# A change to a kernel

A Trainium2 kernel in raw Bass. Each change is traced through the code before it is run; then its result is given, and at the end why.

## The reference

~~~python
import jax, jax.numpy as jnp
from jax import lax
import numpy as np
D_MODEL = 1024
BATCH = 1
SEQ = 512
DEPTH = 1
DEC_BATCH = 8
DEC_SEQ = 8
PAST_LEN = 4096
PAGE_SIZE = 128
CONV_WIDTH = 3
CONV_DIM = D_MODEL
GLA_HEADS = 4
GLA_DK = D_MODEL // 2 // GLA_HEADS
GLA_DV = D_MODEL // GLA_HEADS
GLA_RANK = 16
GLA_TAU = 16.0
GLA_CHUNK = 16
D_FF = 2816
EPS = 1e-6
IN_SIZES = (CONV_DIM, CONV_DIM, CONV_DIM,
            GLA_HEADS * GLA_DK, GLA_HEADS * GLA_DK, GLA_HEADS * GLA_DV, GLA_HEADS * GLA_DV, GLA_RANK,
            D_MODEL, D_MODEL)
IN_COLS = sum(IN_SIZES)
kernel_name = "hybrid_conv_gla_convffn_step"
def rmsnorm(x, g):
    x32 = x.astype(jnp.float32)
    y = x32 * lax.rsqrt(jnp.mean(x32 * x32, axis=-1, keepdims=True) + EPS)
    return (y * g.astype(jnp.float32)).astype(x.dtype)
def causal_dwconv(u, buf, w, b):
    T = u.shape[1]
    ext = jnp.concatenate([buf.astype(u.dtype), u], axis=1)
    y = b + sum(w[j] * ext[:, j:j + T] for j in range(CONV_WIDTH))
    return y, ext[:, -(CONV_WIDTH - 1):]
def gla_recurrence(q, k, v, log_a, s0):
    B, T = q.shape[:2]
    L = GLA_CHUNK
    n = -(-T // L)
    pad = n * L - T
    def prep(t):
        t = jnp.pad(t, ((0, 0), (0, pad), (0, 0), (0, 0)))
        return t.reshape(B, n, L, t.shape[2], t.shape[3]).transpose(1, 0, 3, 2, 4)
    qc, kc, vc, ac = prep(q), prep(k), prep(v), prep(log_a)
    mask = jnp.tril(jnp.ones((L, L), dtype=bool))[None, None, :, :, None]
    def step(S, inp):
        qi, ki, vi, ai = inp
        qi = qi.astype(jnp.float32); ki = ki.astype(jnp.float32); vi = vi.astype(jnp.float32)
        bcum = jnp.cumsum(ai.astype(jnp.float32), axis=2)
        diff = bcum[:, :, :, None, :] - bcum[:, :, None, :, :]
        decay = jnp.exp(jnp.where(mask, diff, -jnp.inf))
        scores = jnp.einsum('bhtd,bhsd,bhtsd->bhts', qi, ki, decay)
        intra = jnp.einsum('bhts,bhsv->bhtv', scores, vi)
        inter = jnp.einsum('bhtd,bhdv->bhtv', qi * jnp.exp(bcum), S)
        b_last = bcum[:, :, -1:, :]
        S_new = jnp.exp(b_last[:, :, 0, :])[..., None] * S + jnp.einsum(
            'bhsd,bhsv->bhdv', ki * jnp.exp(b_last - bcum), vi)
        return S_new, intra + inter
    S_fin, o = lax.scan(step, s0.astype(jnp.float32), (qc, kc, vc, ac))
    o = o.transpose(1, 0, 3, 2, 4).reshape(B, n * L, GLA_HEADS, GLA_DV)[:, :T]
    return o, S_fin
def layer(x, c, conv_buf, gla_state, ffn_buf,
          w_ada, b_ada, norm_pre1, norm_post1, norm_pre2, norm_post2,
          w_in, conv_w, conv_b, w_a2, b_a, gla_norm, w_out,
          w_up, ffn_conv_w, ffn_conv_b, w_down):
    Bn, T = x.shape[:2]
    mod = jax.nn.silu(c) @ w_ada + b_ada
    sh1, sc1, g1, sh2, sc2, g2 = jnp.split(mod, 6, axis=-1)
    h = rmsnorm(x, norm_pre1) * (1 + sc1[:, None]) + sh1[:, None]
    proj = h @ w_in
    split_idx = [int(s) for s in np.cumsum(IN_SIZES)[:-1]]
    bg, cg, ua, q, k, v, r, lr, ga, gb = jnp.split(proj, split_idx, axis=-1)
    conv_out, conv_buf_new = causal_dwconv(cg * ua, conv_buf, conv_w, conv_b)
    y_a = bg * conv_out
    q = q.reshape(Bn, T, GLA_HEADS, GLA_DK) * (GLA_DK ** -0.5)
    k = k.reshape(Bn, T, GLA_HEADS, GLA_DK)
    v = v.reshape(Bn, T, GLA_HEADS, GLA_DV)
    log_a = jax.nn.log_sigmoid((lr @ w_a2 + b_a).astype(jnp.float32)) / GLA_TAU
    log_a = log_a.reshape(Bn, T, GLA_HEADS, GLA_DK)
    o, gla_state_new = gla_recurrence(q, k, v, log_a, gla_state)
    o = rmsnorm(o.astype(x.dtype), gla_norm)
    y_b = o.reshape(Bn, T, GLA_HEADS * GLA_DV) * jax.nn.silu(r)
    merged = jax.nn.sigmoid(ga) * y_a + jax.nn.sigmoid(gb) * y_b
    x = x + g1[:, None] * rmsnorm(merged @ w_out, norm_post1)
    h2 = rmsnorm(x, norm_pre2) * (1 + sc2[:, None]) + sh2[:, None]
    a, gt = jnp.split(h2 @ w_up, 2, axis=-1)
    a_conv, ffn_buf_new = causal_dwconv(a, ffn_buf, ffn_conv_w, ffn_conv_b)
    f = (jax.nn.gelu(a_conv) * gt) @ w_down
    x = x + g2[:, None] * rmsnorm(f, norm_post2)
    return x, conv_buf_new, gla_state_new.astype(gla_state.dtype), ffn_buf_new
def setup_inputs(seed: int = 0) -> dict:
    key = jax.random.key(seed)
    ks = jax.random.split(key, 32)
    nrm = jax.random.normal
    f32 = jnp.float32
    d = D_MODEL
    hk = GLA_HEADS * GLA_DK
    return {
        "x_prompt": nrm(ks[0], (BATCH, SEQ, d), f32),
        "x_sample": nrm(ks[1], (DEC_BATCH, DEC_SEQ, d), f32),
        "c_prompt": nrm(ks[2], (BATCH, d), f32),
        "c_sample": nrm(ks[3], (DEC_BATCH, d), f32),
        "state_conv_mix": nrm(ks[4], (DEPTH, DEC_BATCH, CONV_WIDTH - 1, CONV_DIM), f32),
        "state_gla": 0.3 * nrm(ks[5], (DEPTH, DEC_BATCH, GLA_HEADS, GLA_DK, GLA_DV), f32),
        "state_conv_ffn": nrm(ks[6], (DEPTH, DEC_BATCH, CONV_WIDTH - 1, D_FF), f32),
        "w_ada": 0.5 * d ** -0.5 * nrm(ks[7], (DEPTH, d, 6 * d), f32),
        "b_ada": 0.01 * nrm(ks[8], (DEPTH, 6 * d), f32),
        "norm_pre1": 1.0 + 0.1 * nrm(ks[9], (DEPTH, d), f32),
        "norm_post1": 1.0 + 0.1 * nrm(ks[10], (DEPTH, d), f32),
        "norm_pre2": 1.0 + 0.1 * nrm(ks[11], (DEPTH, d), f32),
        "norm_post2": 1.0 + 0.1 * nrm(ks[12], (DEPTH, d), f32),
        "w_in": d ** -0.5 * nrm(ks[13], (DEPTH, d, IN_COLS), f32),
        "conv_w": CONV_WIDTH ** -0.5 * nrm(ks[14], (DEPTH, CONV_WIDTH, CONV_DIM), f32),
        "conv_b": 0.01 * nrm(ks[15], (DEPTH, CONV_DIM), f32),
        "w_a2": GLA_RANK ** -0.5 * nrm(ks[16], (DEPTH, GLA_RANK, hk), f32),
        "b_a": 0.1 * nrm(ks[17], (DEPTH, hk), f32),
        "gla_norm": 1.0 + 0.1 * nrm(ks[18], (DEPTH, GLA_HEADS, GLA_DV), f32),
        "w_out": d ** -0.5 * nrm(ks[19], (DEPTH, d, d), f32),
        "w_up": d ** -0.5 * nrm(ks[20], (DEPTH, d, 2 * D_FF), f32),
        "ffn_conv_w": CONV_WIDTH ** -0.5 * nrm(ks[21], (DEPTH, CONV_WIDTH, D_FF), f32),
        "ffn_conv_b": 0.01 * nrm(ks[22], (DEPTH, D_FF), f32),
        "w_down": D_FF ** -0.5 * nrm(ks[23], (DEPTH, D_FF, d), f32),
    }
def reference(x_prompt, x_sample, c_prompt, c_sample, state_conv_mix, state_gla, state_conv_ffn,
              w_ada, b_ada, norm_pre1, norm_post1, norm_pre2, norm_post2,
              w_in, conv_w, conv_b, w_a2, b_a, gla_norm, w_out,
              w_up, ffn_conv_w, ffn_conv_b, w_down):
    xp, xs = x_prompt, x_sample
    pc, pg, pf, sc, sg, sf = [], [], [], [], [], []
    for l in range(DEPTH):
        weights = (w_ada[l], b_ada[l], norm_pre1[l], norm_post1[l], norm_pre2[l], norm_post2[l],
                   w_in[l], conv_w[l], conv_b[l], w_a2[l], b_a[l], gla_norm[l], w_out[l],
                   w_up[l], ffn_conv_w[l], ffn_conv_b[l], w_down[l])
        zc = jnp.zeros((xp.shape[0], CONV_WIDTH - 1, CONV_DIM), xp.dtype)
        zg = jnp.zeros((xp.shape[0], GLA_HEADS, GLA_DK, GLA_DV), state_gla.dtype)
        zf = jnp.zeros((xp.shape[0], CONV_WIDTH - 1, D_FF), xp.dtype)
        xp, c1, g1, f1 = layer(xp, c_prompt, zc, zg, zf, *weights)
        xs, c2, g2, f2 = layer(xs, c_sample, state_conv_mix[l], state_gla[l], state_conv_ffn[l], *weights)
        pc.append(c1); pg.append(g1); pf.append(f1)
        sc.append(c2); sg.append(g2); sf.append(f2)
    return (xp, xs,
            jnp.stack(pc), jnp.stack(pg), jnp.stack(pf),
            jnp.stack(sc), jnp.stack(sg), jnp.stack(sf))
_drawn_inputs = setup_inputs
def setup_inputs(seed=0):
    import zlib
    import numpy as np
    out = dict(_drawn_inputs(seed))
    spreads = {}
    factors = {'conv_b': 45.381, 'gla_norm': 3.847, 'ffn_conv_b': 22.245}
    for name, (base, spread) in spreads.items():
        noise = np.random.default_rng([zlib.crc32(name.encode()), seed]).standard_normal(out[name].shape)
        drawn = base * np.exp(spread * noise) if base else spread * noise
        out[name] = __import__('jax').numpy.asarray(drawn.astype(out[name].dtype))
    for name, factor in factors.items():
        out[name] = (out[name] * factor).astype(out[name].dtype)
    return out
~~~

## The kernel

This version passes the check below. Parts that the changes do not touch are left out, as marked.

~~~python
import numpy as np
import concourse.bass as bass
from concourse import mybir
F32 = mybir.dt.float32
F32R = mybir.dt.float32r
I32 = mybir.dt.int32
ALU = mybir.AluOpType
ACT = mybir.ActivationFunctionType
P = 128
D = 1024
KT = D // P
SEQ = 512
NS, TS = 8, 8
T = SEQ + NS * TS
HALF = T // 2
TT = 5
ROWS = [P, P, P, P, NS * TS]
HEADS, DK, DV = 4, 128, 256
RANK = 16
FF = 2816
FT = FF // P
# ... lines 22 to 24 left out
EXT = 2 + SEQ + NS * (2 + TS)
# ... lines 26 to 28 left out
IN_Q, IN_K, IN_V = 3 * D, 3 * D + HEADS * DK, 3 * D + 2 * HEADS * DK
# ... lines 30 to 33 left out
TILE_K, TILE_Q, TILE_V = 0, HEADS, 2 * HEADS
TILE_C1 = TILE_V + 8
TILE_C2 = TILE_C1 + 4 * KT
TILE_WO = TILE_C2 + 2 * KT
# ... lines 38 to 42 left out
MIXED = (0, 1, 2, 4, 3)
# ... lines 44 to 50 left out
def layer_program(nc, a):
    base = 1152
    at = base
    def place(name, shape, dtype=F32, offset=None):
# ... lines 55 to 59 left out
        return nc.alloc_sbuf_tensor_at(name, shape, dtype, offset=offset)
    raw = [place(f"raw{i}", [P, 1024]) for i in range(2)]
    w_hi = [place(f"w_hi{i}", [P, 1024], F32R) for i in range(4)]
    w_lo = [place(f"w_lo{i}", [P, 1024], F32R) for i in range(4)]
    x_at = at
    x_tok = place("x_tok", [P, TT, D])
    v_tok = place("v_tok", [P, TT, D], offset=x_at)
    h_at = at
    h_hi = place("h_hi", [P, KT, T], F32R)
    h_lo = place("h_lo", [P, KT, T], F32R)
    g_at = at
    at += 106496
    ada_first = place("ada_first", [P, KT, 2 * D], offset=g_at)
# ... lines 73 to 75 left out
    suf = place("suf", [P, HEADS, T], offset=g_at + 27648)
# ... lines 77 to 81 left out
    h32 = place("h32", [P, KT, T], offset=g_at + 69632)
# ... lines 83 to 90 left out
    rows_ada0 = place("rows_ada0", [P, 512], offset=g_at + 96256)
# ... lines 92 to 121 left out
    rows_mix = place("rows_mix", [P, P], offset=t_at + 1536)
    rows_ff0 = place("rows_ff0", [P, 3, P], offset=t_at + 2048)
    w_lr = place("w_lr", [P, KT, 32], offset=t_at + 3584)
    w_a2 = place("w_a2", [P, HEADS * DK], offset=t_at + 4608)
    lr = place("lr", [P, HALF], offset=t_at + 6656)
# ... lines 127 to 130 left out
    prm = place("prm", [P, 124])
# ... lines 132 to 134 left out
    c_wide = place("c_wide", [P, KT, 32])
    fold_sum = place("fold_sum", [P, 64], offset=g_at + 66560)
    fold_all = place("fold_all", [P, 9])
    mix0 = place("mix0", [P, 16, KT])
    ff0 = place("ff0", [P, 16, FT])
    mod = place("mod", [P, 48, 9])
    ident = place("ident", [P, P])
    mask = place("mask", [P, 7, 64])
    own = place("own", [P, 7, 2])
    mul1 = place("mul1", [P, KT, 9])
# ... lines 145 to 158 left out
    bank = [nc.alloc_psum_tensor(f"pair{i}", [P, 2, 512], F32) for i in range(4)]
    def one_bank(b):
        return bank[b // 2][:, b % 2, :]
    B_ADA, PRE1, POST1, PRE2, POST2, CW, CB, B_A, GN = 0, 48, 56, 64, 72, 80, 104, 112, 116
    FW, FB = 0, 66
    sems = {}
    def S(name):
        if name not in sems:
            sems[name] = nc.alloc_semaphore(name)
        return sems[name]
    w_in, w_up, w_down, w_out, w_ada = (a[n][0] for n in ("w_in", "w_up", "w_down", "w_out", "w_ada"))
    def in_cols(c0):
        return w_in[:, c0:c0 + P].rearrange("(k p) c -> p k c", p=P)
    def spread(v, n):
        if len(v.shape) == 2:
            return v.rearrange("p (m o) -> p m o", o=1).to_broadcast([v.shape[0], v.shape[1], n])
        return v.rearrange("p k (m o) -> p k m o", o=1).to_broadcast([v.shape[0], v.shape[1], v.shape[2], n])
# ... lines 176 to 184 left out
    def halves(buf):
        return buf.rearrange("p (a t) -> p a t", a=2)
    def out2(pair):
        return bank[pair][:, :, 0:HALF]
    def conv_pieces(pair, buf, first, s_step, s_skip):
        s_at = first + SEQ
        smp = buf[:, s_at:s_at + NS * s_step].rearrange("p (s w) -> p s w", w=s_step)[:, :, s_skip:s_skip + TS]
        return [
            (bank[pair][:, 0, 0:HALF], buf[:, first:first + HALF], 0, HALF),
            (bank[pair][:, 1, 0:SEQ - HALF], buf[:, first + HALF:first + SEQ], HALF, SEQ),
            (bank[pair][:, 1, SEQ - HALF:HALF].rearrange("p (s w) -> p s w", w=TS), smp, SEQ, T),
        ]
    def piece(buf, lo, hi):
        v = buf[:, lo:hi]
        return v.rearrange("p (s w) -> p s w", w=TS) if lo == SEQ else v
    def c1_pair(j, i):
# ... lines 201 to 213 stand in the diff
        landed_at.append((raw_name(n), so_far[raw_name(n)]))
# ... lines 215 to 222 stand in the diff
    def wo_pair(t):
        return (2 * t + 2) % 3
    def w_pair(n):
        slot = n % 4
        if TILE_WO <= n < TILE_UP:
            slot = WO_SLOT[n - TILE_WO]
            if slot is None:
                return wo_own[n - TILE_WO]
        return w_hi[slot], w_lo[slot]
# ... lines 232 to 255 left out
    def qd_exp(act, lv):
        B = LEVELS[lv]
# ... lines 258 to 266 left out
        act.activation(dst, src, ACT.Exp, scale=TAU_INV).then_inc(S("qd_exp"), 1)
# ... lines 268 to 322 left out
    def tails(dve, dst, name):
        dve.tensor_copy(dst[:, 0:2], ext[:, SEQ:SEQ + 2]).then_inc(S(name), 1)
        last = ext[:, S0E:EXT].rearrange("p (s w) -> p s w", w=TS + 2)[:, :, TS:TS + 2]
        dve.tensor_copy(dst[:, 2:18].rearrange("p (s w) -> p s w", w=2), last).then_inc(S(name), 1)
    def dve_level(dve, lv):
        B = LEVELS[lv]
        if B:
# ... lines 330 to 343 left out
            def side(buf, s, last=False):
# ... lines 345 to 354 left out
    def take_item(dve, i):
        lv, chunks = items[i]
        B = LEVELS[lv]
        src = one_bank(7)
# ... lines 359 to 403 left out
    def h2_views(t):
        m = ROWS[t]
        src = bank[3][:, :, :].rearrange("p a (k t) -> p (a k) t", t=P)[:, :, 0:m]
        dst = h2_32[:, :, 0:m]
        if t // 4 == 0:
            mul, add = (v.to_broadcast([P, KT, P]) for v in (mul2[:, :, 0:1], mod[:, 24:32, 0:1]))
        else:
            src = src.rearrange("p k (s t) -> p k s t", t=TS)
            dst = dst.rearrange("p k (s t) -> p k s t", t=TS)
            mul, add = (spread(v, TS) for v in (mul2[:, :, 1:9], mod[:, 24:32, 1:9]))
        return src, dst, mul, add
    def h2_scale(dve, x):
        src, dst, mul, _ = h2_views(MIXED[x])
# ... lines 417 to 421 left out
    def h2_shift(dve, x):
        _, dst, _, add = h2_views(MIXED[x])
# ... lines 424 to 431 left out
    with nc.Block() as block:
        @block.sync
        def _(sp):
            def load_raw(n, src):
                if raw_free(n) > 0:
                    sp.wait_ge(S("w_lo_done"), raw_free(n))
                dst = raw_tile(n)[:, :]
                if len(src.shape) == 3:
                    dst = dst.rearrange("p (k c) -> p k c", k=src.shape[1])
                if in_blocks(n) == 1:
                    sp.dma_start(dst, src).then_inc(S(raw_name(n)), 16)
                else:
                    for i in range(KT):
                        sp.dma_start(dst[:, i, :], src[:, i, :]).then_inc(S(raw_name(n)), 16)
# ... lines 446 to 449 left out
            def load_ada(x):
                if x >= 4:
                    sp.wait_ge(S("ada_mm"), (x - 4) // 2 + 1)
                c0 = 2 * D + 512 * (x // 4)
                sp.dma_start(k2(ada_raw[x % 4]), ada_v[x % 4, :, :, c0:c0 + 512]).then_inc(S(f"ada_raw_in{x % 4}"), 16)
            for t in (0, 1, NCH, 3, 2):
                src = a["x_sample"].rearrange("b t d -> (b t) d") if t == NCH else a["x_prompt"][0, P * t:P * t + P, :]
                sp.dma_start(x_tok[0:ROWS[t], t, :], src).then_inc(S(f"x_in{t}"), 16)
            small = []
            r = 0
            for name in ("b_ada", "norm_pre1", "norm_post1", "norm_pre2", "norm_post2"):
                n = a[name].shape[1] // P
# ... lines 462 to 464 left out
            small.append((rows[r + 24:r + 32, :], a["conv_b"].rearrange("o (j p) -> (o j) p", p=P)))
            small.append((rows[r + 32:r + 36, :], a["b_a"].rearrange("o (j p) -> (o j) p", p=P)))
            small.append((rows[r + 36:r + 44, :], a["gla_norm"][0].rearrange("h (j p) -> (h j) p", p=P)))
            small.append((rows_ffn[0:66, :], a["ffn_conv_w"][0].rearrange("w (j p) -> (w j) p", p=P)))
            small.append((rows_ffn[66:88, :], a["ffn_conv_b"].rearrange("o (j p) -> (o j) p", p=P)))
            small.append((rows_mix[:, :], a["state_conv_mix"][0].rearrange("s w (j p) -> (s w j) p", p=P)))
            ffr = a["state_conv_ffn"][0].rearrange("s w (j p) -> (s w j) p", p=P)
# ... lines 472 to 493 stand in the diff
                load_raw(TILE_V + n, v_w[n % 4, :, :, 512 * (n // 4):512 * (n // 4) + 512])
                if n < 2:
                    load_c1(TILE_C1 + 2 + n)
                elif n < 6:
                    load_ada(n - 2)
            def load_c2(n):
                load_raw(TILE_C2 + n, in_cols((IN_R, IN_GB)[n % 2] + P * (n // 2)))
            for n in (TILE_C1, TILE_C1 + 1):
                load_c1(n)
            for i in range(4, 4 * KT):
                load_c1(TILE_C1 + i)
# ... lines 505 to 572 left out
        def _(pool):
            pool.memset(ident[:, :], 0.0).then_inc(S("p_set"), 1)
# ... lines 575 to 589 left out
            pool.affine_select(out=sides, in_=sides, compare_op=ALU.is_ge, fill=0.0, base=0,
                               pattern=[[-72, 2], [-32, 2], [-2 * TS, 2]], channel_multiplier=1).then_inc(S("p_sel"), 1)
            pool.wait_ge(S("p_sel"), 8)
            pool.affine_select(out=sides, in_=sides, compare_op=ALU.is_ge, fill=0.0, base=TS - 1,
                               pattern=[[72, 2], [32, 2], [2 * TS, 2]], channel_multiplier=-1).then_inc(S("p_sel"), 1)
            pool.wait_ge(S("p_sel"), 9)
            pool.tensor_tensor(own[:, 4:6, :], own[:, 0:2, :], own[:, 2:4, :], ALU.add).then_inc(S("p_sel"), 1)
            pool.wait_ge(S("p_sel"), 10)
            pool.tensor_tensor(own[:, 6, :], own[:, 4, :], own[:, 5, :], ALU.add).then_inc(S("consts"), 1)
            def low(n, hi, lo, done):
                pool.wait_ge(S("w_hi_done"), done)
# ... lines 601 to 608 stand in the diff
                    low(r, w_hi[r][:, :], w_lo[r][:, :], g * 4 + (r + 1))
            with pool.Fori(TILE_C1 // 4, TILE_C2 // 4) as g:
                for r in range(4):
                    low(TILE_C1 + r, w_hi[r][:, :], w_lo[r][:, :], g * 4 + (r + 1))
            for r in range(4):
                low(TILE_C2 + r, w_hi[r][:, :], w_lo[r][:, :], TILE_C2 + r + 1)
            pool.wait_ge(S("decayed"), 2)
            pool.memset(q_own[:, :], 0.0).then_inc(S("p_set"), 1)
            pool.wait_ge(S("p_set"), 6)
            pool.wait_ge(S("back"), KT)
            for h in range(HEADS):
# ... lines 620 to 625 left out
                pool.tensor_tensor(k_own[:, :, :], k_tok[:, NCH, :].rearrange("p (o d) -> p o d", o=1)
                                   .to_broadcast([P, 2, DK]), spread(own[:, 6, :], DK), ALU.mult).then_inc(S("k_own"), 1)
                pool.tensor_copy(q_own[:, :].rearrange("p (s w) -> p s w", w=32 + TS)[:, :, 0:TS],
                                 q[:, h, SEQ:T].rearrange("p (s w) -> p s w", w=TS)).then_inc(S("q_own"), 1)
                for r in range(4 if h < HEADS - 1 else KT):
                    n = TILE_C2 + 4 * h + 4 + r
                    hi, lo = w_pair(n)
                    if n == TILE_WO + 1:
                        pool.wait_ge(S("w_lo_done"), TILE_WO)
# ... lines 635 to 641 left out
        def _(act):
            def high(n, turn=0):
                if isinstance(turn, int):
                    n, turn = n + 4 * turn, 0
                if n >= TILES:
                    return
                name, count = raw_landed(n)
                act.wait_ge(S(name), turn * 32 + count)
                dst = w_pair(n)[0][:, :]
                if not TILE_WO <= n < TILE_UP:
                    if n >= 4:
                        act.wait_ge(S("ring_free"), turn * 4 + (freed(n) - 4))
                elif WO_SLOT[n - TILE_WO] is not None:
                    act.wait_ge(S("ring_free"), TILE_C2 + 4 * (HEADS - 1) + WO_SLOT[n - TILE_WO] + 1)
                elif n == TILE_WO + 1:
                    act.wait_ge(S("w_lo_done"), TILE_WO - 1)
                elif n == TILE_WO + 5:
                    act.wait_ge(S("os_mm"), HEADS)
                    act.wait_ge(S("state_stored"), 16 * HEADS)
                    act.wait_ge(S("s_stored2"), 64)
                act.activation(dst, raw_tile(n)[:, :], ACT.Copy).then_inc(S("w_hi_done"), 1)
# ... lines 663 to 667 left out
            for x, t in enumerate((0, NCH, 2)):
                n = ROWS[t]
# ... lines 670 to 672 left out
                act.activation(sq0[0:n, :], x_tok[0:n, t, :], ACT.Square, accum_out=st_x[0:n, 0, t:t + 1]) \
                   .then_inc(S("x_sq"), 1)
            act.wait_ge(S("x_sq"), 3)
            act.wait_ge(S("x_sq_odd"), 2)
            for n, t, w in ((P, 0, NCH), (NS * TS, NCH, 1)):
                act.activation(st_x[0:n, 1, t:t + w], st_x[0:n, 0, t:t + w], ACT.Sqrt, bias=eps[0:n, :],
                               scale=1.0 / D).then_inc(S("x_root"), 1)
# ... lines 680 to 702 stand in the diff
                high(n + 3)
                dst = (k if n < 4 else q)[:, n % 4, :]
# ... lines 705 to 713 stand in the diff
                    act.wait_ge(S("h_lo_done"), KT)
                    act.activation(h_smp_hl[:, :, 0:64], h_hi[:, :, SEQ:T].bitcast(F32), ACT.Copy).then_inc(S("stacked"), 1)
                    act.activation(h_smp_hl[:, :, 64:P], h_lo[:, :, SEQ:T].bitcast(F32), ACT.Copy).then_inc(S("stacked"), 1)
            act.wait_ge(S("z_abs"), 4)
            act.activation(suf[:, :, :], suf[:, :, :], ACT.Exp, scale=-1.0).then_inc(S("z_abs"), 1)
            act.wait_ge(S("z_abs"), 5)
            act.activation(suf[:, :, :], suf[:, :, :], ACT.Ln, bias=one[:, :]).then_inc(S("z_abs"), 1)
            for n in range(TILE_V, TILE_C1):
                high(n + 3)
                if n % 4 == 3:
                    for t in range(TT):
# ... lines 725 to 727 left out
                        else:
                            act.wait_ge(S("ring_free"), n + 1)
                        src, cols = one_bank(V_BANK[c][t]), slice(512 * c, 512 * c + 512)
                        if t == NCH:
                            act.activation(v_tok[0:m, t, cols], src[64:P, :], ACT.Copy).then_inc(S("v_done"), 1)
                            act.activation(v_tok[64:P, t, cols], src[0:m, :], ACT.Copy).then_inc(S("v_done"), 1)
                        else:
                            act.activation(v_tok[:, t, cols], src[:, :], ACT.Copy).then_inc(S("v_done"), 1)
            for j in range(KT):
                n = TILE_C1 + 4 * j
                high(n + 3)
                act.wait_ge(S("ring_free"), n + 1)
# ... lines 740 to 764 left out
            for h in range(HEADS):
                n = TILE_C2 + 4 * h
                last = h == HEADS - 1
# ... lines 768 to 902 left out
        def _(dve):
            dve.wait_ge(S("c_sig"), 1)
            dve.tensor_tensor(c_t[:, :].rearrange("p (j s) -> p s j", j=KT),
                              one_bank(2)[:, 0:72].rearrange("p (s j) -> p s j", j=KT),
                              c_sig[:, :].rearrange("p (s j) -> p s j", j=KT), ALU.mult).then_inc(S("c_split"), 1)
            c_view = c_t[:, :].rearrange("p (j s) -> p j s", j=KT)
            dve.wait_ge(S("c_split"), 1)
            dve.tensor_copy(c_wide[:, :, 0:9], c_view).then_inc(S("c_split"), 1)
            dve.memset(c_wide[:, :, 9:32], 0.0).then_inc(S("c_split"), 1)
            dve.wait_ge(S("consts"), 1)
            dve.tensor_tensor(fold_sum[:, :], ident[:, 0:64], ident[:, 64:P], ALU.add).then_inc(S("c_split"), 1)
            dve.wait_ge(S("c_split"), 4)
            dve.tensor_tensor(fold_all[:, :], fold_sum[:, 0:9], fold_sum[:, 32:41], ALU.add).then_inc(S("c_split"), 1)
            for t in range(1, TT, 2):
# ... lines 917 to 919 left out
                dve.scalar_tensor_tensor(sq1[:, :], x_tok[:, t, :], 1.0, x_tok[:, t, :], ALU.mult, ALU.mult,
                                         accum_out=st_x[:, 0, t:t + 1]).then_inc(S("x_sq_odd"), 1)
            for n, t, w in ((P, 0, NCH), (NS * TS, NCH, 1)):
                dve.wait_ge(S("x_root"), t // NCH + 1)
                dve.reciprocal(st_x[0:n, 2, t:t + w], st_x[0:n, 1, t:t + w]).then_inc(S("rstd"), 1)
            dve.wait_ge(S("rstd"), 2)
            for t in range(TT):
                n = ROWS[t]
                dve.tensor_scalar(x_tok[0:n, t, :], x_tok[0:n, t, :], st_x[0:n, 2, t:t + 1], None, ALU.mult) \
                   .then_inc(S("xn_done"), 1)
# ... lines 930 to 972 stand in the diff
                dve.tensor_scalar(halves(pre[:, h, :]), out2(3), prm[:, B_A + h:B_A + h + 1], 0.0, ALU.add, ALU.min) \
                   .then_inc(S("z_min"), 1)
            dve.memset(score[:, :, :], 0.0).then_inc(S("zeroed"), 1)
            dve.wait_ge(S("z_abs"), 6)
            dve.wait_ge(S("z_min"), 4)
            dve.tensor_tensor(pre[:, :, :], pre[:, :, :], suf[:, :, :], ALU.subtract).then_inc(S("z_min"), 1)
            dve.wait_ge(S("z_min"), 5)
            dve.memset(suf[:, :, :], 0.0).then_inc(S("level_set"), 1)
            dve.memset(ext[:, 0:2], 0.0).then_inc(S("zeroed"), 1)
            for c in range(2):
                dve.wait_ge(S("v_done"), 6 * (c + 1))
                v_smp = v_tok[:, NCH, 512 * c:512 * c + 512]
                dve.tensor_tensor(v_smp, v_smp, one_bank(V_BANK[c][NCH])[:, :], ALU.add).then_inc(S("v_summed"), 1)
# ... lines 986 to 988 left out
            for j in range(KT):
# ... lines 990 to 996 left out
                dve.tensor_copy(hist, mix0[:, :, j].rearrange("p (s w) -> p s w", w=2)).then_inc(S("hist"), 1)
# ... lines 998 to 1194 left out
            for t in range(TT):
# ... lines 1196 to 1199 left out
                dve.tensor_tensor(y_half[0:m, t, :], y_half[0:m, t, :], gate2[0:m, g, 0:512], ALU.mult).then_inc(S("fin_a"), 1)
            for x, t in enumerate(LAST):
                m, g = ROWS[t], t // 4
                y_last = one_bank((TT + t) % 8)[0:m, :]
                last = buf_fin[0:m, x % 2, :]
                if t == NCH:
                    dve.wait_ge(S("smp_low"), 2)
                    dve.tensor_tensor(smp_low[:, 1, :], y_last, smp_low[:, 1, :], ALU.add).then_inc(S("smp_low"), 1)
# ... lines 1208 to 1212 left out
                dve.tensor_tensor(last, y_last, gate2[0:m, g, 512:1024], ALU.mult).then_inc(S("fin_a"), 1)
# ... lines 1214 to 1217 left out
                for half, scaled in enumerate((y_half[0:m, t, :], last)):
                    y = x_tok[0:m, t, 512 * half:512 * half + 512]
                    dve.scalar_tensor_tensor(y, scaled, st_f[0:m, 0, t:t + 1], y, ALU.mult, ALU.add).then_inc(S("y_out"), 1)
        @block.tensor
        def _(pe):
            pe.wait_ge(S("consts"), 1)
            pe.wait_ge(S("c_in"), 32)
# ... lines 1225 to 1278 stand in the diff
                        ins = pe.matmul(one_bank(6)[rows, 0:HALF], w_lr[:, x, :], h32[:, x, HALF * half:HALF * half + HALF],
# ... lines 1280 to 1300 stand in the diff
                    for w, x, p in ((hi, x_hi, 0), (hi, x_lo, 1), (lo, x_hi, 2)):
                        for half in token_halves:
                            ins = pe.matmul(bank[pair][:, half, 0:HALF], w[:, i, :],
                                            x[:, i, HALF * half:HALF * half + HALF],
# ... lines 1305 to 1334 stand in the diff
                wh, wl = k2(w_hi[n % 4]), k2(w_lo[n % 4])
                for t in tiles:
                    m = ROWS[t]
                    if smp is not None and t == NCH:
                        dst = one_bank(banks[t])
                        first_i, last_i = smp[:, 2 * g, :], smp[:, 2 * g + 1, :]
                        pe.matmul(dst, first_i, wh[:, 0, :], start=first, stop=False)
                        pe.matmul(dst[0:64, :], first_i[:, 0:64], wl[:, 0, :], start=False, stop=False)
                        pe.matmul(dst[0:64, :], last_i[:, 0:64], wl[:, 1, :], start=False, stop=False)
                        ins = pe.matmul(dst, last_i, wh[:, 1, :], start=False, stop=last)
# ... lines 1345 to 1354 left out
            for n in range(8):
                c = n // 4
                pe.wait_ge(S("w_lo_done"), TILE_V + n + 1)
                if n == 0:
                    pe.wait_ge(S("kq_done"), 7)
                    pe.wait_ge(S("z_min"), 4)
# ... lines 1361 to 1369 left out
            def score_item(i):
                lv, chunks = items[i]
                B = LEVELS[lv]
# ... lines 1373 to 1383 left out
                for c in chunks:
                    w = ROWS[c]
                    for h in range(HEADS):
                        wide = max(B, 16) if B else 32
                        for g in range(w // 32):
# ... lines 1389 to 1391 left out
                            else:
# ... lines 1393 to 1395 left out
                                first = (h * T + P * c) // 2 if B < 8 else (h * SEQ + P * c) // 2
# ... lines 1397 to 1496 left out
            def sample_deltas(h):
# ... lines 1498 to 1500 left out
                for u in range(2):
                    for s in range(4):
                        side = slice(64 * (s % 2) + 32 * (s // 2), 64 * (s % 2) + 32 * (s // 2) + 32)
# ... lines 1504 to 1626 left out
            def ftails_to_rows():
                pe.wait_ge(S("ftail_done"), 2 * FT)
                for i in range(4):
                    lo, m = ((P * i, (P, P, 96)[i]) if i < 3 else (0, 44))
# ... lines 1631 to 1680 left out
    for name, shape in _OUTS:
# ... lines 1682 to 1685 left out
~~~

## The check

Each version is built for the chip and then run in the instruction-level simulator with its race detector on. The run must end, and the outputs must be finite and agree with the reference within bounds. A version can fail by a data race, a semaphore race, a deadlock, NaN or inf, wrong values, a read of memory that it has not written, or a refusal by the build. The simulator fills memory that was never written with NaN and refuses most reads of bytes that still belong to an earlier tile. The race detector takes semaphore waits and drains, with what follows from them, as order. Queue order serves between TensorE's matmuls and transposes, except in the row-tile case below; on another engine it does not order a compute instruction's write after an earlier compute instruction's read, whatever the distance. It also counts as data races, when nothing orders them, two engines on one PSUM bank and 32-partition quadrant, reads included; two matmuls from different row tiles of one tiling mode into one bank and quadrant; and two Pool instructions in which different Q7 cores both read or both write the same 16 partitions, the cores being counted from each operand's start partition. A wait on an engine's compute instruction covers its earlier compute instructions. Most reads of SBUF or PSUM bytes last written under another tensor's name are refused, padding included.

## Change 1, to the kernel above

~~~diff
--- before.py
+++ after.py
@@ -201,13 +201,13 @@
         return (4 * j + i) % 3
     ada_raw = [raw_c[i] for i in (0, 1, 4, 5)]
     def raw_tile(n):
-        if TILE_C1 <= n < TILE_WO and n % 4 > 1:
+        if n == 2 or TILE_C1 <= n < TILE_WO and n % 4 > 1:
             return raw_c[n % 4]
         return raw[n % 2]
     def in_blocks(n):
-        return KT if n < TILE_V or TILE_C1 <= n < TILE_WO else 1
+        return KT if 3 <= n < TILE_V or TILE_C1 <= n < TILE_WO else 1
     def raw_name(n):
-        return f"raw_c_in{n % 4}" if TILE_C1 <= n < TILE_WO and n % 4 > 1 else f"raw_in{n % 2}"
+        return f"raw_c_in{n % 4}" if n == 2 or TILE_C1 <= n < TILE_WO and n % 4 > 1 else f"raw_in{n % 2}"
     landed_at, so_far = [], {}
     for n in range(TILES):
         so_far[raw_name(n)] = so_far.setdefault(raw_name(n), 0) + 16 * in_blocks(n)
@@ -215,8 +215,8 @@
     def raw_landed(n):
         return landed_at[n]
     def raw_free(n):
-        if n < 2 or TILE_C1 + 2 <= n < TILE_C1 + 4:
-            return 0
+        if n < 3 or TILE_C1 + 2 <= n < TILE_C1 + 4:
+            return 0 if n < 3 else 3
         return n - 3 if TILE_C1 + 4 <= n < TILE_WO + 2 else n - 1
     def m_row(j):
         return j % 2 * HEADS + j // 2
@@ -472,22 +472,31 @@
             for i in range(3):
                 n = min(P, 352 - P * i)
                 small.append((rows_ff0[0:n, i, :], ffr[P * i:P * i + n, :]))
+            def load_ada_first(i, half):
+                src = w_ada[P * i:P * i + P, 0:2 * D].rearrange("p (s h c) -> p s h c", s=2, h=2)
+                dst = ada_first[:, i, :].rearrange("p (s h c) -> p s h c", s=2, h=2)
+                sp.dma_start(dst[:, :, half, :], src[:, :, half, :]).then_inc(S(f"ada_in{4 * half + i // 2}"), 16)
             for i in range(KT):
-                sp.dma_start(ada_first[:, i, :], w_ada[P * i:P * i + P, 0:2 * D]).then_inc(S(f"ada_in{i}"), 16)
+                load_ada_first(i, 0)
                 for dst, src in small[3 * i:3 * i + 3]:
                     sp.dma_start(dst, src).then_inc(S("rows_in"), 16)
             load_raw(TILE_K, in_cols(IN_K))
             sp.dma_start(w_lr[:, :, 0:RANK], w_in[:, IN_LR:IN_LR + RANK].rearrange("(k p) c -> p k c", p=P)) \
               .then_inc(S("lr_in"), 16)
+            load_ada_first(0, 1)
             load_raw(TILE_K + 1, in_cols(IN_K + DK))
+            for i in (1, 2):
+                load_ada_first(i, 1)
+            load_raw(TILE_K + 2, in_cols(IN_K + 2 * DK))
+            for i in range(3, KT):
+                load_ada_first(i, 1)
             sp.wait_ge(S("lr_zero"), 2)
             for g in range(4):
                 sp.dma_start(w_a2[32 * g:32 * g + RANK, :], a["w_a2"][0]).then_inc(S("a2_in"), 16)
-            for h in range(2, HEADS):
-                load_raw(TILE_K + h, in_cols(IN_K + h * DK))
+            load_raw(TILE_K + 3, in_cols(IN_K + 3 * DK))
             for h in range(HEADS):
                 load_raw(TILE_Q + h, in_cols(IN_Q + h * DK))
-            sp.wait_ge(S("back0"), 1)
+            sp.wait_ge(S("back0"), 2)
             sp.wait_ge(S("x_sq"), 3)
             v_w = w_in[:, IN_V:IN_V + D].rearrange("(g k p) c -> g p k c", p=P, k=2)
             for n in range(8):
@@ -601,8 +610,7 @@
                 pool.tensor_tensor(lo, raw_tile(n)[:, :], hi.bitcast(F32), ALU.subtract).then_inc(S("w_lo_done"), 1)
             pool.memset(w_lr[:, :, RANK:32], 0.0).then_inc(S("lr_zero"), 1)
             pool.memset(w_a2[:, :], 0.0).then_inc(S("lr_zero"), 1)
-            pool.wait_ge(S("w_lo_done"), 2)
-            for n in (2, 3):
+            for n in range(4):
                 low(n, w_hi[n][:, :], w_lo[n][:, :], n + 1)
             with pool.Fori(1, TILE_C1 // 4) as g:
                 for r in range(4):
@@ -680,23 +688,30 @@
             for t in range(TT):
                 n = ROWS[t]
                 act.wait_ge(S("x_tr"), t + 1)
-                src = bank[2 + t % 2][:, :, :].rearrange("p a (k t) -> p (a k) t", t=P)[:, :, 0:n]
+                src = bank[1 + t % 2][:, :, :].rearrange("p a (k t) -> p (a k) t", t=P)[:, :, 0:n]
                 act.activation(h32[:, :, P * t:P * t + n], src, ACT.Copy).then_inc(S("x_ch"), 1)
-            act.wait_ge(S("ada0_mm"), 1)
-            act.activation(rows_ada0[:, :], one_bank(0)[:, :], ACT.Copy).then_inc(S("rows0_done"), 1)
-            high(0)
-            act.wait_ge(S("h_smp"), 2)
-            for i in range(KT):
-                if i < 4:
-                    act.wait_ge(S("h32_done"), i + 1)
+            def h_high(i):
+                if i % 4 == 0:
+                    act.wait_ge(S("h32_act"), i // 4 + 1)
+                    act.wait_ge(S("h_smp"), i // 2 + 2)
                 else:
-                    act.activation(h32[:, i, 0:SEQ], h32[:, i, 0:SEQ], ACT.Identity, bias=mod[:, i, 0:1],
-                                   scale=mul1[:, i, 0:1]).then_inc(S("h32_act"), 1)
-                    act.wait_ge(S("h32_act"), i - 3)
+                    act.wait_ge(S("h32_done"), 3 * (i // 4) + i % 4)
                 act.activation(h_hi[:, i, :], h32[:, i, :], ACT.Copy).then_inc(S("h_hi_done"), 1)
-                if i == 3:
+            for half in range(2):
+                act.wait_ge(S("ada0_mm"), half + 1)
+                act.activation(rows_ada0[:, 0:256], one_bank(7)[:, 0:256], ACT.Copy).then_inc(S("rows0_done"), 1)
+                i = 4 * half
+                act.wait_ge(S("mul1_done"), 3 * (half + 1))
+                act.activation(h32[:, i, 0:SEQ], h32[:, i, 0:SEQ], ACT.Identity, bias=mod[:, i, 0:1],
+                               scale=mul1[:, i, 0:1]).then_inc(S("h32_act"), 1)
+                h_high(i)
+                if half == 0:
+                    high(0)
+                for x in range(1, 4):
+                    h_high(i + x)
+                if half == 0:
                     high(1)
-            high(2)
+                    high(2)
             act.wait_ge(S("lr_mm"), 1)
             act.activation(lr[:, :], one_bank(6)[:, 0:HALF], ACT.Copy).then_inc(S("lr_done"), 1)
             for n in range(8):
@@ -705,9 +720,10 @@
                 act.wait_ge(S("ring_free"), n + 1)
                 act.activation(halves(dst), out2(n % 3), ACT.Copy, scale=1.0 if n < 4 else DK ** -0.5) \
                    .then_inc(S("kq_done"), 1)
-                if n < 4:
-                    act.wait_ge(S("z_mm"), n + 1)
-                    act.activation(halves(suf[:, n, :]), out2(3), ACT.Abs, bias=prm[:, B_A + n:B_A + n + 1]) \
+                if 2 <= n < 6:
+                    z = n - 2
+                    act.wait_ge(S("z_mm"), z + 1)
+                    act.activation(halves(suf[:, z, :]), out2(3), ACT.Abs, bias=prm[:, B_A + z:B_A + z + 1]) \
                        .then_inc(S("z_abs"), 1)
                 if n == 4:
                     act.wait_ge(S("h_hi_done"), KT)
@@ -930,43 +946,42 @@
             dve.wait_ge(S("rows_tr"), 1)
             dve.tensor_copy(prm[:, :], one_bank(6)[:, 0:124]).then_inc(S("prm_done"), 1)
             dve.tensor_copy(ffp[:, :], one_bank(6)[:, P:P + 88]).then_inc(S("prm_done"), 1)
-            dve.tensor_copy(mix0[:, :, :].rearrange("p a j -> p (a j)"), one_bank(7)[:, 0:P]).then_inc(S("prm_done"), 1)
-            dve.tensor_copy(ff0[:, :, :].rearrange("p a j -> p (a j)"), one_bank(7)[:, P:P + 352]) \
+            dve.tensor_copy(mix0[:, :, :].rearrange("p a j -> p (a j)"), one_bank(0)[:, 0:P]).then_inc(S("prm_done"), 1)
+            dve.tensor_copy(ff0[:, :, :].rearrange("p a j -> p (a j)"), one_bank(0)[:, P:P + 352]) \
                .then_inc(S("prm_done"), 1)
-            def first_low(n):
-                dve.wait_ge(S("w_hi_done"), n + 1)
-                dve.tensor_tensor(w_lo[n][:, :], raw[n][:, :], w_hi[n][:, :].bitcast(F32), ALU.subtract).then_inc(S("w_lo_done"), 1)
-            dve.wait_ge(S("back0"), 1)
+            def quarter(v, half, b):
+                if len(v.shape) == 2:
+                    return v.rearrange("p (s h g b) -> p s h g b", s=2, h=2, g=2)[:, :, half, :, b]
+                return v.rearrange("p (s h g b) n -> p s h g b n", s=2, h=2, g=2)[:, :, half, :, b, :]
             dve.wait_ge(S("prm_done"), 4)
-            dve.tensor_tensor(mod[:, 0:16, :].rearrange("p (g b) s -> p g b s", g=4),
-                              one_bank(4).rearrange("p (b g s) -> p g b s", b=4, g=4)[:, :, :, 0:9],
-                              spread(prm[:, 0:16].rearrange("p (g b) -> p g b", g=4), 9), ALU.add).then_inc(S("mod_done"), 1)
-            dve.wait_ge(S("mod_done"), 1)
-            dve.scalar_tensor_tensor(mul1[:, :, :], mod[:, 8:16, :], 1.0, spread(prm[:, PRE1:PRE1 + 8], 9),
-                                     ALU.add, ALU.mult).then_inc(S("mul1_done"), 1)
-            dve.wait_ge(S("mul1_done"), 1)
-            def h_low(i):
-                if i >= 4:
-                    dve.wait_ge(S("h32_act"), i - 3)
-                dve.wait_ge(S("h_hi_done"), i + 1)
-                dve.tensor_tensor(h_lo[:, i, :], h32[:, i, :], h_hi[:, i, :].bitcast(F32), ALU.subtract) \
-                   .then_inc(S("h_lo_done"), 1)
-            def h_prompt(i):
-                dve.tensor_scalar(h32[:, i, 0:SEQ], h32[:, i, 0:SEQ], mul1[:, i, 0:1], mod[:, i, 0:1], ALU.mult, ALU.add) \
-                   .then_inc(S("h32_done"), 1)
-            dve.wait_ge(S("x_ch"), TT)
-            h_smp = h32[:, :, SEQ:T].rearrange("p k (s t) -> p k s t", t=TS)
-            dve.tensor_tensor(h_smp, h_smp, spread(mul1[:, :, 1:9], TS), ALU.mult).then_inc(S("h_smp"), 1)
-            h_prompt(0)
-            dve.wait_ge(S("h_smp"), 1)
-            dve.tensor_tensor(h_smp, h_smp, spread(mod[:, 0:8, 1:9], TS), ALU.add).then_inc(S("h_smp"), 1)
-            for i in range(1, 4):
-                h_prompt(i)
-            dve.wait_ge(S("h_smp"), 2)
-            for i in range(KT):
-                h_low(i)
-                if i in (1, 3):
-                    first_low(i // 2)
+            for half in range(2):
+                blocks = slice(4 * half, 4 * half + 4)
+                dve.wait_ge(S("back0"), half + 1)
+                for b in range(2):
+                    back = one_bank(7)[:, 256 + P * b:256 + P * b + P].rearrange("p (s g n) -> p s g n", s=2, g=2)[:, :, :, 0:9]
+                    dve.tensor_tensor(quarter(mod[:, 0:16, :], half, b), back, spread(quarter(prm[:, 0:16], half, b), 9),
+                                      ALU.add).then_inc(S("mul1_done"), 1)
+                dve.wait_ge(S("mul1_done"), 3 * half + 2)
+                dve.scalar_tensor_tensor(mul1[:, blocks, :], mod[:, 8 + 4 * half:12 + 4 * half, :], 1.0,
+                                         spread(prm[:, PRE1 + 4 * half:PRE1 + 4 * half + 4], 9), ALU.add, ALU.mult) \
+                   .then_inc(S("mul1_done"), 1)
+                dve.wait_ge(S("mul1_done"), 3 * half + 3)
+                if half == 0:
+                    dve.wait_ge(S("x_ch"), TT)
+                h_smp = h32[:, blocks, SEQ:T].rearrange("p k (s t) -> p k s t", t=TS)
+                dve.tensor_tensor(h_smp, h_smp, spread(mul1[:, blocks, 1:9], TS), ALU.mult).then_inc(S("h_smp"), 1)
+                dve.wait_ge(S("h_smp"), 2 * half + 1)
+                dve.tensor_tensor(h_smp, h_smp, spread(mod[:, blocks, 1:9], TS), ALU.add).then_inc(S("h_smp"), 1)
+                for i in range(4 * half + 1, 4 * half + 4):
+                    dve.tensor_scalar(h32[:, i, 0:SEQ], h32[:, i, 0:SEQ], mul1[:, i, 0:1], mod[:, i, 0:1], ALU.mult, ALU.add) \
+                       .then_inc(S("h32_done"), 1)
+                dve.wait_ge(S("h_smp"), 2 * half + 2)
+                for i in range(4 * half, 4 * half + 4):
+                    dve.wait_ge(S("h_hi_done"), i + 1)
+                    dve.wait_ge(S("h32_done"), 3 * (i // 4) + i % 4)
+                    dve.tensor_tensor(h_lo[:, i, :], h32[:, i, :], h_hi[:, i, :].bitcast(F32), ALU.subtract) \
+                       .then_inc(S("h_lo_done"), 1)
+            dve.memset(fold_sum[:, 0:1], 0.0).then_inc(S("mod_done"), 1)
             for h in range(HEADS):
                 dve.wait_ge(S("z_mm"), h + 1)
                 dve.wait_ge(S("z_abs"), h + 1)
@@ -1225,54 +1240,53 @@
             pe.transpose(one_bank(2)[:, 0:72], rows_c[0:72, :], ident[0:72, 0:72]).then_inc(S("c_tr"), 1)
             def parameters():
                 pe.wait_ge(S("rows_in"), 16 * 15)
-                pe.wait_ge(S("x_ch"), 4)
                 pe.transpose(one_bank(6)[:, 0:124], rows[0:124, :], ident[0:124, 0:124])
                 pe.transpose(one_bank(6)[:, P:P + 88], rows_ffn[0:88, :], ident[0:88, 0:88])
-                pe.transpose(one_bank(7)[:, 0:P], rows_mix[:, :], ident[:, :])
+                pe.transpose(one_bank(0)[:, 0:P], rows_mix[:, :], ident[:, :])
                 for i in range(3):
                     n = min(P, 352 - P * i)
-                    ins = pe.transpose(one_bank(7)[:, P + P * i:P + P * i + n], rows_ff0[0:n, i, :], ident[0:n, 0:n])
+                    ins = pe.transpose(one_bank(0)[:, P + P * i:P + P * i + n], rows_ff0[0:n, i, :], ident[0:n, 0:n])
                 ins.then_inc(S("rows_tr"), 1)
-            def ada(dst, i, hi, lo, first, last):
-                for p, w in enumerate((hi, lo)):
-                    ins = pe.matmul(dst, c_hl[:, i, :], w, start=first and p == 0, stop=last and p == 1)
-                return ins
             spare = one_bank(1)
             def keep_warm(n):
                 for _ in range(n):
                     pe.transpose(spare[:, 0:P], ident[:, :], ident[:, :])
-            def ada_first_rows(i):
-                pe.wait_ge(S(f"ada_in{i}"), 16)
+            def ada_first_rows(i, half):
+                pe.wait_ge(S(f"ada_in{4 * half + i // 2}"), 32)
                 for g in range(4):
-                    ins = pe.matmul(one_bank(0)[32 * g:32 * g + 32, :], c_wide[:, i, :], ada_first[:, i, 512 * g:512 * g + 512],
+                    c0 = D * (g // 2) + 512 * half + 256 * (g % 2)
+                    ins = pe.matmul(one_bank(7)[32 * g:32 * g + 32, 0:256], c_wide[:, i, :], ada_first[:, i, c0:c0 + 256],
                                     start=i == 0, stop=i == KT - 1)
                 if i == KT - 1:
                     ins.then_inc(S("ada0_mm"), 1)
+            def ada_first_back(half):
+                pe.wait_ge(S("rows0_done"), half + 1)
+                for b in range(2):
+                    ins = pe.transpose(one_bank(7)[:, 256 + P * b:256 + P * b + P], rows_ada0[:, P * b:P * b + P], ident[:, :])
+                ins.then_inc(S("back0"), 1)
             keep_warm(36)
             pe.wait_ge(S("c_split"), 3)
-            for i in range(KT):
-                if i < TT:
-                    n = ROWS[i]
-                    pe.wait_ge(S("xn_done"), i + 1)
-                    if i >= 2:
-                        pe.wait_ge(S("x_ch"), i - 1)
-                    for m in range(KT):
-                        dst = bank[2 + i % 2][:, m // 4, P * (m % 4):P * (m % 4) + n]
-                        ins = pe.transpose(dst, x_tok[0:n, i, P * m:P * m + P], ident[0:n, 0:n])
-                    ins.then_inc(S("x_tr"), 1)
-                ada_first_rows(i)
-                if i == TT:
-                    parameters()
-                if i < KT - 1:
-                    keep_warm(6)
-            pe.wait_ge(S("rows0_done"), 1)
-            for b in range(4):
-                ins = pe.transpose(one_bank(4)[:, P * b:P * b + P], rows_ada0[:, P * b:P * b + P], ident[:, :])
-            ins.then_inc(S("back0"), 1)
+            for i in range(2):
+                ada_first_rows(i, 0)
+            for t in range(TT):
+                n = ROWS[t]
+                pe.wait_ge(S("xn_done"), t + 1)
+                if t == 0:
+                    pe.wait_ge(S("c_split"), 1)
+                if t >= 2:
+                    pe.wait_ge(S("x_ch"), t - 1)
+                for m in range(KT):
+                    dst = bank[1 + t % 2][:, m // 4, P * (m % 4):P * (m % 4) + n]
+                    ins = pe.transpose(dst, x_tok[0:n, t, P * m:P * m + P], ident[0:n, 0:n])
+                ins.then_inc(S("x_tr"), 1)
+                ada_first_rows(t + 2, 0)
+            parameters()
+            ada_first_rows(KT - 1, 0)
+            keep_warm(6)
+            ada_first_back(0)
             keep_warm(12)
             def lr_rows(i):
-                if i < 4:
-                    pe.wait_ge(S("h32_done"), i + 2)
+                pe.wait_ge(S("h_hi_done"), i + 2)
                 for half in range(2):
                     for x in (i, i + 1):
                         rows = slice(64 * half + 32 * (x % 2), 64 * half + 32 * (x % 2) + 32)
@@ -1280,21 +1294,19 @@
                                         start=i == 0, stop=i == KT - 2)
                 if i == KT - 2:
                     ins.then_inc(S("lr_mm"), 1)
-            def first_pass(n, p):
+            def key_block(n, p, i):
                 hi, lo = kc(w_hi[n]), kc(w_lo[n])
                 w, x = ((hi, h_hi), (lo, h_hi), (hi, h_lo))[p]
-                for i in range(KT):
-                    if n == 0 and p == 0:
-                        pe.wait_ge(S("h_hi_done"), i + 1)
-                    elif n == 0 and p == 2:
-                        pe.wait_ge(S("h_lo_done"), i + 1)
-                    for half in range(2):
-                        ins = pe.matmul(bank[n][:, half, 0:HALF], w[:, i, :], x[:, i, HALF * half:HALF * half + HALF],
-                                        start=i == 0 and p == 0, stop=i == KT - 1 and p == 2)
-                    if n == 0 and p == 0 and i % 2:
-                        lr_rows(i - 1)
-                if p == 2:
-                    ins.then_inc(S("ring_free"), 1)
+                for token_half in range(2):
+                    ins = pe.matmul(bank[n][:, token_half, 0:HALF], w[:, i, :], x[:, i, HALF * token_half:HALF * token_half + HALF],
+                                    start=i == 0 and p == 0, stop=i == KT - 1 and p == 2)
+                return ins
+            def key_pass(n, p):
+                pe.wait_ge(S("w_lo_done" if p == 1 else "w_hi_done"), n + 1)
+                for i in range(4):
+                    if n == 0 and p != 1:
+                        pe.wait_ge(S("h_lo_done" if p == 2 else "h_hi_done"), i + 1)
+                    key_block(n, p, i)
             def channel_tile(hi, lo, pair, xs, part=None, token_halves=(0, 1)):
                 x_hi, x_lo = xs
                 for i in range(KT) if part is None else range(4 * part, 4 * part + 4):
@@ -1305,30 +1317,58 @@
                                             start=i == 0 and p == 0, stop=i == KT - 1 and p == 2)
                 if part != 0 and token_halves[-1] == 1:
                     ins.then_inc(S("ring_free"), 1)
+            pe.wait_ge(S("prm_done"), 4)
+            pe.wait_ge(S("x_ch"), TT)
+            key_pass(0, 0)
+            pe.wait_ge(S("mul1_done"), 2)
+            ada_first_rows(0, 1)
+            ada_first_rows(1, 1)
             pe.wait_ge(S("lr_in"), 16)
             pe.wait_ge(S("lr_zero"), 2)
-            pe.wait_ge(S("prm_done"), 4)
-            pe.wait_ge(S("mod_done"), 1)
-            for p in range(2):
-                for n in range(2):
-                    pe.wait_ge(S("w_lo_done" if p else "w_hi_done"), n + 1)
-                    first_pass(n, p)
-            for n in range(8):
-                if n < 2:
-                    first_pass(n, 2)
-                else:
+            lr_rows(0)
+            lr_rows(2)
+            key_pass(0, 2)
+            ada_first_rows(2, 1)
+            key_pass(1, 0)
+            ada_first_rows(3, 1)
+            key_pass(0, 1)
+            ada_first_rows(4, 1)
+            key_pass(1, 2)
+            key_pass(2, 0)
+            ada_first_rows(5, 1)
+            ada_first_rows(6, 1)
+            ada_first_rows(7, 1)
+            key_pass(2, 2)
+            ada_first_back(1)
+            key_pass(1, 1)
+            key_pass(2, 1)
+            for i in range(4, KT):
+                pe.wait_ge(S("h_hi_done"), i + 1)
+                for p in range(2):
+                    for n in range(3):
+                        key_block(n, p, i)
+                if i % 2:
+                    lr_rows(i - 1)
+            for n in range(3):
+                for i in range(4, KT):
+                    if n == 0:
+                        pe.wait_ge(S("h_lo_done"), i + 1)
+                    ins = key_block(n, 2, i)
+                ins.then_inc(S("ring_free"), 1)
+            for n in range(2, 8):
+                if n >= 3:
                     pe.wait_ge(S("w_lo_done"), n + 1)
-                    if n >= 3:
-                        pe.wait_ge(S("kq_done"), n - 2)
+                    pe.wait_ge(S("kq_done"), n - 2)
                     channel_tile(kc(w_hi[n % 4]), kc(w_lo[n % 4]), n % 3, (h_hi, h_lo))
-                if n < 4:
+                if n < 6:
+                    z = n - 2
                     pe.wait_ge(S("lr_done"), 1)
                     pe.wait_ge(S("a2_in"), 64)
-                    if n > 0:
-                        pe.wait_ge(S("z_min"), n)
+                    if z > 0:
+                        pe.wait_ge(S("z_min"), z)
                     for half in range(2):
                         side = slice(64 * half, 64 * half + 64)
-                        ins = pe.matmul(bank[3][:, half, 0:HALF], w_a2[side, DK * n:DK * n + DK], lr[side, :],
+                        ins = pe.matmul(bank[3][:, half, 0:HALF], w_a2[side, DK * z:DK * z + DK], lr[side, :],
                                         start=True, stop=True)
                     ins.then_inc(S("z_mm"), 1)
             def token_tiles(n, g, banks, x_hi, x_lo, first, last, done, tiles=range(TT), smp=None):
~~~

### Trace

1. The hunks, in order.
- Raw mapping: `raw_tile(2)` and `raw_name(2)` move to `raw_c[2]` / `raw_c_in2`. Tiles 0 to 2 land as one DMA each. `raw_free` is 0 for n < 3 and 3 for tiles 18 and 19.
- SP: `ada_first` is loaded in column halves on `ada_in0..7`. Loads of tiles 1, 2 and 3 are interleaved. The wait on `back0` becomes 2.
- Pool: `low` now covers tiles 0 to 3 before the `Fori`; the wait on `w_lo_done` 2 is removed.
- ACT: x copies leave pairs 1 and 2; `rows_ada0[:, 0:256]` is copied twice from bank 7; `h_high` is interleaved with `high(0..2)`; the z Abs shifts to n = 2..5.
- DVE: parameters come from banks 6 and 0; `mod` / `mul1` are done per half; `first_low` is gone; `fold_sum` gets a memset.
- PE: parameters use banks 6 and 0, ada rows and backs use bank 7, and keys 0 to 2 are accumulated in pairs 0 to 2.

2. Constants: `TILE_K` = 0, `TILE_Q` = 4, `TILE_V` = 8, `TILE_C1` = 16, `TILE_C2` = 48. `landed_at` for tile 2 is (`raw_c_in2`, 16), and for tile 18 it is 16 + 128 = 144 on the same name. `load_raw` issues one DMA for tile 2 and eight for tile 18. The counts agree.

3. Ring reuse. Tile 3 waits `w_lo_done` 2, and tile 1 was the last in `raw[1]`. Tile 4 waits 3, after tile 0 in `raw[0]`. Tile 18 waits 3, after the low of tile 2. These would suffice if tile 2 were the only early reader of `raw_c[2]`. Is it?

4. Pool readers: `low(n, hi, lo, done)` computes `pool.tensor_tensor(lo, raw_tile(n)[:, :], hi.bitcast(F32), ALU.subtract)`. The loop `with pool.Fori(1, TILE_C1 // 4) as g` runs g = 1, 2, 3 and its body is `low(r, w_hi[r][:, :], w_lo[r][:, :], g * 4 + (r + 1))`. The first argument is r, not the tile number, so the operand is `raw_tile(r)`. Before the change, r = 0..3 gave `raw[0], raw[1], raw[0], raw[1]`, which is right for tiles 4 to 15. Now r = 2 satisfies `n == 2` and gives `raw_c[2]`.

5. By hand at r = 2:
- g = 1, tile 6: SP puts tile 6 in `raw[0]`, since `raw_tile(6)` is `raw[6 % 2]`. ACT's `high(6)` reads `raw[0]`. Pool subtracts from `raw_c[2]`.
- g = 2, tile 10, and g = 3, tile 14: the same mismatch.
The list `raw_c` is defined on lines left out. It has its own semaphores, and tiles 18 and 19 used `raw_c[2]`, `raw_c[3]` beside 16 and 17 in `raw[0]`, `raw[1]`, so it is a separate buffer.

6. Values: for tile 6, `raw_c[2]` still holds key tile 2 if nothing unseen covers it. Then w_lo = W2 − hi(W6), and the three products give about W2·h in place of W6·h. Query head 2 would be finite and grossly wrong. Does something fail before the comparison?

7. Order against the DMA of tile 18. In the V loop at n = 0, SP runs `load_raw(8, ...)`, which waits `w_lo_done` ≥ 7, then `load_c1(TILE_C1 + 2)`, which is tile 18 into `raw_c[2]`. The body of `load_c1` is left out, but its argument selects the tile. The wait of 7 covers Pool's read for tile 6, so that read is ordered before the write.

8. Tile 10: Pool waits `w_hi_done` ≥ 11. ACT's `high(10)` waits only `raw_in0` for the landing of tile 10, plus ring space. The first wait on `raw_c_in2` at tile 18's count is in `high(18)`, issued at n = 15 of the V loop. No wait on `raw_c_in2` at tile 18's count therefore orders Pool's read of `raw_c[2]` for tile 10 after the eight writes of tile 18.

9. Could SP's queue order help, as DMA 18 is issued before DMA 10? The Trainium skill's DMA page states that DMAs on one issuing engine do not complete in order and that only the full semaphore count shows landing. The opposite order, read before write, would need SP to wait `w_lo_done` ≥ 11 before issuing 18; it has waited for 7. So no wait on `raw_c_in2` or `w_lo_done` orders the write and the read in either direction. Tile 14's read likewise follows no wait on `raw_c_in2` at tile 18's count, as `high(14)` waits on `raw_in0`.

10. The remaining places, PSUM. `parameters` writes banks 6 and 0; DVE reads them up to `prm_done` 4, and PE waits for that before `key_pass(0, 0)` and `lr_rows`. x transposes use banks 2 to 5, freed by `x_ch`. Bank 2's earlier `c_tr` readers are covered by `c_split`. Ada half 1 restarts bank 7 after `mul1_done` 2, which covers both DVE adds. ACT's bank 7 copy precedes `rows0_done`, on which PE waits for the back. No conflict appears.

11. ACT's second write of `rows_ada0` waits `ada0_mm` 2; that is a later PE instruction than the half 0 transposes, so their reads are covered. `z` matmuls use bank 7 after `h_hi_done` 8, itself behind `mul1_done` 6.

12. Deadlock: `high(0)` follows `h_high(0)`, which needs `mul1_done` 3 and `h_smp` 2, both DVE products of half 0. `key_pass(0, 2)` needs `h_lo_done` 4, which needs `h_hi_done` 4, issued before `high(1)`. Half 1's `ada0_mm` needs `w_hi_done` 3 and `w_lo_done` 1, all earlier. No cycle is visible. The `ada_in` totals are 2 × 16 = 32.

13. Removed waits: `mod_done` is still raised by the added memset. `sp.wait_ge(S("x_sq"), 3)` no longer precedes the tile 2 load; whether `sq0` overlaps `raw_c[2]` is on lines left out and stays open.

14. Weighing: the certain fault is `raw_tile(r)` at r = 2 in the unchanged `Fori` body. It gives wrong low parts for tiles 6, 10 and 14, and likely an unordered Pool read against the DMA of tile 18. The race is met during the run, before outputs are compared. The forecast is a data race on `raw_c[2]`, with wrong values as the fault that would show behind it.

Verdict before the run: it fails with a data race (chance of passing: 4 in 100).

### Result

The version gave wrong values.

~~~text
output 0 (1, 512, 1024): relative error 2.663e-01 (under 2e-2 is asked for); farthest at (0, 441, 703): -3.4177942276000977 for 0.3177333474159241
output 1 (8, 8, 1024): relative error 2.393e-01 (under 2e-2 is asked for); farthest at (2, 3, 761): 0.5767920017242432 for -1.9015593528747559
output 2 (1, 1, 2, 1024): relative error 6.722e-06 (under 2e-2 is asked for); farthest at (0, 0, 0, 748): 6.753759860992432 for 6.753824234008789
output 3 (1, 1, 4, 128, 256): relative error 7.029e-01 (under 2e-2 is asked for); farthest at (0, 0, 1, 39, 156): 1.8887739181518555 for -21.11675453186035
output 4 (1, 1, 2, 2816): relative error 2.416e-01 (under 2e-2 is asked for); farthest at (0, 0, 1, 1591): 1.0415213108062744 for 2.128492593765259
output 5 (1, 8, 2, 1024): relative error 5.909e-06 (under 2e-2 is asked for); farthest at (0, 2, 1, 241): 10.27940559387207 for 10.27951717376709
output 6 (1, 8, 4, 128, 256): relative error 6.948e-01 (under 2e-2 is asked for); farthest at (0, 4, 2, 49, 87): -19.49488067626953 for -3.71048903465271
output 7 (1, 8, 2, 2816): relative error 2.225e-01 (under 2e-2 is asked for); farthest at (0, 1, 0, 1360): 1.113983392715454 for 0.11014137417078018
~~~

## Trying a fix

Steps 4 and 5 found it: `raw_tile(r)` at r = 2 spoils tiles 6, 10 and 14. The values carry the states, outputs 3 and 6, off by 7.029e-01 and 6.948e-01; convolution outputs 2 and 5 stay near 6e-06. The `Fori` needs a steady-state tile number.

~~~diff
--- before.py
+++ after.py
@@ -615,5 +615,5 @@
             with pool.Fori(1, TILE_C1 // 4) as g:
                 for r in range(4):
-                    low(r, w_hi[r][:, :], w_lo[r][:, :], g * 4 + (r + 1))
+                    low(4 + r, w_hi[r][:, :], w_lo[r][:, :], g * 4 + (r + 1))
             with pool.Fori(TILE_C1 // 4, TILE_C2 // 4) as g:
                 for r in range(4):
~~~

With `4 + r` the operands are `raw[0]`, `raw[1]`, `raw[0]`, `raw[1]`, the buffers that hold tiles 4 to 15, while the counts stay as they were. Pool then reads `raw_c[2]` only for tile 2 before tile 18 lands, so step 8's pair goes too. The remaining risk is another wrong value that these wrong values hid. The printed waits and bank uses look sound. Chance of passing: 87 in 100.

The patched version passed the check.

The run confirms the cause: with `low(4 + r, ...)` alone, all outputs agree. The patch cures the fault, adds no order and gives up no part of the change. The passing check also reports no race on the left-out placements that the forecast left open. The patched version was not run on a chip. The later loops pass `TILE_C1 + r` and `TILE_C2 + r`, which select the right buffers, so no other printed place needs mending.

## Why change 1 failed

The rule comes from the code: a loop operand is fixed by the number that the body passes, so that number has to stand for every tile of the loop. Before the change `raw_tile(2)` was `raw[0]`, also the buffer of tiles 6, 10 and 14, and that protected the line. A chip would execute the same wrong subtraction, so it would be harmed too (not run).

The trace in hindsight. Steps 4 to 6 reached the cause. Step 14 went wrong: "The race is met during the run, before outputs are compared." It ranked the accesses of steps 8 and 9, which it took for unordered, above a fault that occurs on every schedule, although tile 6's read was already shown ordered in step 7 and wrong.

The run reported values and no race. The printed lines show no wait on tile 18's own count before the reads for tiles 10 and 14, but those tiles' loads are issued after tile 18's on SP's queue, and their full `raw_in0` counts, waited for before the reads, land only after every earlier write of the same SDMA engines. Step 9's DMA rule remains true of the chip; whatever bytes those reads meet there (not run), each content is wrong. In the patched version, before tile 18 only tile 2's high and low parts read `raw_c[2]`, and `raw_free(18)` = 3 covers both.

Step 6 stopped at query head 2. Tiles 10 and 14 carry V, each two of eight contraction blocks for one column half. A quarter of the contraction replaced by unrelated weights of about equal spread gives a relative error near sqrt(2 × 1/4) = 0.71, which would have predicted both wrong states.

Step 13 misread the old order: `sp.wait_ge(S("x_sq"), 3)` followed the tile 2 load before the change too, and was not removed. What is new is that tile 2 is put in `raw_c[2]` ahead of it.

To carry over. When a tile-to-buffer map gains a special case for one index, check every loop that passes a representative index instead of the tile's own number. Rank a wrong operand met on every schedule ahead of a possible race on the same buffer, unless the pair is shown to be unordered: a race is met before outputs are compared.
